# A change to a kernel

A Trainium2 kernel in Tile. Each change is traced through the code before it is run; then its result is given, and at the end why.

## The inputs

From the reference program:

~~~python
D_MODEL = 1024
BATCH = 1
SEQ = 128
DEPTH = 1
DEC_BATCH = 1
DEC_SEQ = 1024
PAST_LEN = 128
GRID_W = 64
MLA_HEADS = 8
Q_LORA = 384
KV_LORA = 256
QK_NOPE = 64
QK_ROPE = 32
V_DIM = 64
QK_SCALE = (QK_NOPE + QK_ROPE) ** -0.5
QBLK = 128
ROPE_BASE = 10000.0
HG_HEADS = 8
HG_DK = 64
HG_DV = 64
CHUNK = 16
D_FF = 2816
EPS = 1e-6
N_MOD = 9
MLA_W = MLA_HEADS * V_DIM
HG_KW = HG_HEADS * HG_DK
HG_W = HG_HEADS * HG_DV
IN_SPLITS = (Q_LORA, KV_LORA, QK_ROPE, HG_KW, HG_KW, HG_KW, HG_W, HG_W, D_MODEL, D_MODEL)
D_IN = Q_LORA + KV_LORA + QK_ROPE + 3 * HG_KW + 2 * HG_W + 2 * D_MODEL
kernel_name = "hybrid_mla_hgrn2_prefix_dit_step"
_drawn_inputs = setup_inputs
def setup_inputs(seed: int = 0) -> dict:
    key = jax.random.key(seed)
    ks = list(jax.random.split(key, 32))
    D = D_MODEL
    def nrm(shape, s=1.0):
        return s * jax.random.normal(ks.pop(), shape, jnp.float32)
    def gain(shape):
        return 1.0 + nrm(shape, 0.1)
    return {
        "x_prompt": nrm((BATCH, SEQ, D)),
        "x_sample": nrm((DEC_BATCH, DEC_SEQ, D)),
        "cache_ckv": nrm((DEC_BATCH, DEPTH, PAST_LEN, KV_LORA)),
        "cache_krope": nrm((DEC_BATCH, DEPTH, PAST_LEN, QK_ROPE)),
        "state_hgrn": nrm((DEC_BATCH, DEPTH, 2, HG_HEADS, HG_DK, HG_DV), 0.5),
        "c": nrm((DEC_BATCH, D)),
        "c_ctx": nrm((D,)),
        "w_ada": nrm((DEPTH, D, N_MOD * D), 0.5 * D ** -0.5),
        "b_ada": nrm((DEPTH, N_MOD * D), 0.01),
        "norm_g": gain((DEPTH, 3, D)),
        "ffn1_w1": nrm((DEPTH, D, D_FF), D ** -0.5),
        "ffn1_w3": nrm((DEPTH, D, D_FF), D ** -0.5),
        "ffn1_w2": nrm((DEPTH, D_FF, D), D_FF ** -0.5),
        "ffn2_w1": nrm((DEPTH, D, D_FF), D ** -0.5),
        "ffn2_w3": nrm((DEPTH, D, D_FF), D ** -0.5),
        "ffn2_w2": nrm((DEPTH, D_FF, D), D_FF ** -0.5),
        "w_in": nrm((DEPTH, D, D_IN), D ** -0.5),
        "q_norm_g": gain((DEPTH, Q_LORA)),
        "w_qb": nrm((DEPTH, Q_LORA, MLA_HEADS * (QK_NOPE + QK_ROPE)), Q_LORA ** -0.5),
        "kv_norm_g": gain((DEPTH, KV_LORA)),
        "w_kvb": nrm((DEPTH, KV_LORA, MLA_HEADS * (QK_NOPE + V_DIM)), KV_LORA ** -0.5),
        "w_up_attn": nrm((DEPTH, MLA_W, D), MLA_W ** -0.5),
        "hg_gamma": nrm((2, DEPTH + 1, HG_KW), 0.5),
        "hg_norm_g": gain((DEPTH, HG_DV)),
        "w_up_rec": nrm((DEPTH, HG_W, D), HG_W ** -0.5),
        "w_out": nrm((DEPTH, D, D), D ** -0.5),
        "final_g": gain((D,)),
    }
def setup_inputs(seed=0):
    import zlib
    import numpy as np
    out = dict(_drawn_inputs(seed))
    spreads = {}
    factors = {'cache_ckv': 8.0,
     'cache_krope': 8.0,
     'state_hgrn': 8.0,
     'b_ada': 2.716,
     'q_norm_g': 8.0,
     'w_qb': 2.747,
     'hg_norm_g': 5.551}
    for name, (base, spread) in spreads.items():
        noise = np.random.default_rng([zlib.crc32(name.encode()), seed]).standard_normal(out[name].shape)
        drawn = base * np.exp(spread * noise) if base else spread * noise
        out[name] = __import__('jax').numpy.asarray(drawn.astype(out[name].dtype))
    for name, factor in factors.items():
        out[name] = (out[name] * factor).astype(out[name].dtype)
    return out
~~~

## The kernel

This version passes the check below. Parts that the changes do not touch are left out, as marked.

~~~python
from contextlib import ExitStack
from functools import partial
from itertools import chain, islice
import concourse.bass as bass
import concourse.tile as tile
from concourse import mybir
from concourse.bass import ts
F32 = mybir.dt.float32
F32R = mybir.dt.float32r
BF16 = mybir.dt.bfloat16
U8 = mybir.dt.uint8
AF = mybir.ActivationFunctionType
ALU = mybir.AluOpType
AX = mybir.AxisListType
PSUM = bass.MemoryType.PSUM
DRAM = bass.MemoryType.DRAM
P = 128
D = 1024
# ... lines 19 to 21 left out
T = TL + TC
TW = T + 8
CW = 384
NCH = T // CW
FF = 2816
NF = FF // P
ORDER = (2, 0, 1)
FINAL = (768, 1152), (0, 512), (512, 768)
G = 32
H = 8
# ... lines 32 to 35 left out
QW = T // 4
QUARTERS = [(q * QW, (q + 1) * QW) for q in range(4)]
QS = 3, 0, 1, 2
QORDER = [QUARTERS[q] for q in QS]
# ... lines 40 to 42 left out
GROUPS = (3, 2), (7, 3), (13, 3)
# ... lines 44 to 72 left out
class Trunk:
    def __init__(self, tc, a, o):
        self.tc, self.nc, self.a, self.o = tc, tc.nc, a, o
    def run(self):
        self.part, self.mode, self.chunks, self.bg = {}, "ffn1", ORDER, iter(())
# ... lines 78 to 98 left out
    def start(self):
        nc, a, pp, fp = self.nc, self.a, self.pp, self.fp
# ... lines 101 to 127 left out
        def sums(k):
            ps = pp.tile([P, P], F32, tag="ps1", bufs=1, name="adap")
# ... lines 130 to 146 left out
        def vectors(k, row):
            ps = pp.tile([P, 2, 2], F32, tag="ps1", bufs=1, name="adat")
# ... lines 149 to 153 left out
            hi, lo = [t[:, k % 4, QW : QW + 2] for t in self.B[QS[0]][k // 4]]
# ... lines 155 to 163 left out
        def unit(j, q, k):
            (wh, wl), (xh, xl), n = ws[j], self.B[q][k // 4], cols[q]
            term = wh[:, k], wl[:, k], xh[:, k % 4, :n], xl[:, k % 4, :n]
            self.mm3(ps[j, q], [term], start=k == 0, stop=k == KT - 1, pin=pin)
        def spin(n):
            p = pp.tile([P, P], F32, tag="ps1", bufs=1, name="warm")
# ... lines 170 to 172 left out
        def stat(c):
            p = pp.tile([P, CW], F32, tag="ps1", bufs=1, name="nps")
# ... lines 175 to 190 left out
        def gate(q):
            t = self.gated[q] = self.slim("sl")
            pin(nc.vector.tensor_mul(t, ps[0, q][:, :QW], self.rs[:, slice(*QUARTERS[q])]))
# ... lines 194 to 198 left out
        ps = {u: self.bank(t, "ps", cols[u[1]]) for u, t in zip(units, homes)}
        spin(8)
        row = sums(0)
        vectors(0, row)
        spin(5)
        for k in range(KT):
            last = k == KT - 1
# ... lines 206 to 210 left out
            sq = [square(k, c, CW) for c in ORDER] if last else [square(k, v, 2 * QW) for v in range(2)]
            if k and not last:
# ... lines 213 to 217 left out
            for n, (j, q) in enumerate(order):
# ... lines 219 to 221 left out
                if not last and n == (4 if k == 0 else 1):
# ... lines 223 to 225 left out
                if last and 2 < n < 6:
# ... lines 227 to 241 left out
        self.pre = ws, (w1, self.hl(next_raw(1), [P, KT, P], nc.vector, pin))
# ... lines 243 to 284 left out
    def ffn_pools(self, st):
# ... lines 286 to 288 left out
        self.fp = st.enter_context(tc.tile_pool(name="fp", bufs=1, reuse_waits="tile"))
        self.pp = st.enter_context(tc.tile_pool(name="pp", bufs=1, space=PSUM, reuse_waits="tile"))
    def hl(self, raw, shape, eng=None, pin=lambda i: i, home=None):
        if home == "half":
            wh, wl = [[self.half(n, F32R)[:, : D // 2] for _ in range(2)] for n in ("wxh", "wxl")]
            for v in range(2):
                src = raw[:, 0, ts(v, D // 2)]
                self.nc.scalar.copy(wh[v], src)
                self.nc.gpsimd.tensor_sub(wl[v], src, wh[v])
            return wh, wl
        if home in ("pieces", "own"):
# ... lines 300 to 303 left out
            for v in range(2):
                k = slice(4 * v, 4 * v + 4)
# ... lines 306 to 324 left out
    def load_w(self, src, kt, m, pin=lambda i: i, home=None, eng=None):
        raw = self.wp.tile([P, kt, m], F32, tag="raw", bufs=2, name="raw")
        pin(self.nc.sync.dma_start(raw, src))
# ... lines 328 to 393 left out
    def rstd(self, r, ps, w=CW, out=None, pin=lambda i: i):
# ... lines 395 to 400 left out
        pin(nc.scalar.activation(r, ps, AF.Ln, bias=self.epst))
# ... lines 402 to 405 left out
    def stat(self, c, k):
        nc = self.nc
        lo, hi = span(c)
        cs, n = slice(lo, hi), hi - lo
# ... lines 410 to 418 left out
    def norm(self, c, i):
        nc = self.nc
        lo, hi = span(c)
        cs = slice(lo, hi)
# ... lines 423 to 425 left out
        last, tail = self.mode == "mix", i == 2 and c == QORDER[-1]
        if last:
# ... lines 428 to 432 left out
        for k in range(KT):
# ... lines 434 to 437 left out
            if last:
# ... lines 439 to 452 left out
            if i == 2:
                q, r, j = self.place(c)
                nc.sync.dma_start(self.hd[r, k % 4][:, 2 * (k // 4) + j], t)
                th, tl = [v[:, k % 4] for v in self.B[q][k // 4]]
# ... lines 457 to 465 left out
    def stat_end(self, c, out=None):
# ... lines 467 to 469 left out
        ps = self.pp.tile([P, hi - lo], F32, tag=self.st[0], bufs=self.st[1], name="nps")
# ... lines 471 to 477 left out
    def split(self, q, k, pin):
        nc = self.nc
        for lo, hi, s in segs(QUARTERS[q]):
            g = self.gs[:, 0, k, s : s + 1]
            xv = self.x[k][:, lo:hi]
            hv, lv = [t[:, k % 4, lo - q * QW : hi - q * QW] for t in self.B[q][k // 4]]
            pin(nc.scalar.activation(hv, xv, AF.Identity, scale=g))
            pin(nc.vector.scalar_tensor_tensor(lv, xv, g, hv, ALU.mult, ALU.subtract))
    def mm3(self, ps, terms, start=True, stop=True, pin=lambda i: i):
# ... lines 487 to 493 left out
    def dense(self, w, c, tag, bufs, m=P):
# ... lines 495 to 500 left out
    def dense_g(self, w, c, tag, bufs, m=P):
        wh, wl = w
        ps = self.pp.tile([m, CW], F32, tag=tag, bufs=bufs, name=tag)
        cs = slice(c * CW, (c + 1) * CW)
# ... lines 505 to 509 left out
    def down(self, ws, hs, gm, c, m, tag="dn", bufs=3):
        nc = self.nc
        lo, hi = span(c)
        cs = slice(lo, hi)
        ps = self.pp.tile([P, hi - lo], F32, tag=tag, bufs=bufs, name=tag)
# ... lines 515 to 532 left out
    def down_last(self, w2, fs, hs, gm, nxt, early={}):
# ... lines 534 to 547 left out
        tail = iter(())
        for c in self.chunks:
            cs = slice(*span(c))
# ... lines 551 to 560 left out
    def down_final(self, ws, hs, gm):
        nc, pin = self.nc, self.tc.keep_in_program_order
        self.lnexp()
        fin = iter(())
        for lo, hi in FINAL:
            n, first, last = hi - lo, (lo, hi) == FINAL[0], (lo, hi) == FINAL[-1]
            steps = (0, 0, 1, 0, 1, 2, 2, 0) if last else (0, 0, 1, 1, 2, 2, 2, 2)
# ... lines 568 to 572 left out
            if first:
                for m in range(3):
                    early[m] = self.pp.tile([P, n], F32, tag="dn", bufs=3, name="dn")
                    self.mm3(early[m], terms(m)[:3], stop=False, pin=pin)
            for m in range(KT):
# ... lines 578 to 580 left out
                else:
                    ps = self.pp.tile([P, n], F32, tag="dn", bufs=3, name="dn")
                    self.mm3(ps, terms(m)[:2], stop=False, pin=pin)
                    if last and m == 2:
# ... lines 585 to 594 left out
                if last and m > 3:
                    pend.append(sq)
                    if m == 4:
                        stat = self.pp.tile([P, n], F32, tag="up", bufs=3, name="nps")
# ... lines 599 to 603 left out
                if not (last and m == 2):
                    for _ in range(steps[m]):
                        next(fin, None)
            if last:
# ... lines 608 to 618 left out
    def final(self, lo, hi, pin, ps=None):
        nc, n = self.nc, hi - lo
        r = self.rs[:, lo:hi]
        if ps is None:
            ps = self.pp.tile([P, n], F32, tag="st", bufs=1, name="nps")
            pin(nc.tensor.matmul(ps, self.ones, r, start=True, stop=True))
        pin(nc.scalar.activation(r, ps, AF.Ln, bias=self.epst))
# ... lines 626 to 651 left out
    def mixer(self):
# ... lines 653 to 659 left out
        with ExitStack() as st:
            self.fp = st.enter_context(tc.tile_pool(name="hp", bufs=1, reuse_waits="tile"))
            self.pp = st.enter_context(tc.tile_pool(name="pp", bufs=1, space=PSUM, reuse_waits="tile"))
            self.st, self.nt, self.hfb = ("sm", 3), ("t", 3), 2
            self.hgrn()
        with ExitStack() as st:
            self.kp = self.fp = st.enter_context(tc.tile_pool(name="kp", bufs=1, reuse_waits="tile"))
            self.pp = st.enter_context(tc.tile_pool(name="pp", bufs=1, space=PSUM, reuse_waits="tile"))
# ... lines 668 to 670 left out
    def proj_g(self, w, c, tag="mm"):
        return self.dense_g(w, c, tag, 3 if tag == "lv" else self.mmb)
# ... lines 673 to 676 left out
    def proj_f(self, i, h, out):
# ... lines 678 to 681 left out
        for c in ORDER:
# ... lines 683 to 687 left out
            for r, o in ((slice(0, 64), 0), (slice(64, P), 1)):
# ... lines 689 to 693 left out
    def proj_q(self, i, out):
        q = out["q"] = self.tt(F32, "q")
        w = self.load_w(self.a["w_in"][i], KT, P, home="pieces" if i == 2 else "low")
        for c in ORDER:
            ps = yield from self.proj_g(w, c, "lv" if i == 2 and c != ORDER[2] else "mm")
# ... lines 699 to 703 left out
    def proj_v(self, i, out):
# ... lines 705 to 707 left out
        for c in ORDER:
            ps = yield from self.proj_g(w, c, "lv" if i == 3 and c != ORDER[0] else "mm")
# ... lines 710 to 713 left out
    def turn_v(self, out, c, t):
        pt = self.pp.tile([P, CW], F32, tag="sm", bufs=3, name="vt")
# ... lines 716 to 724 left out
    def group(self, *steps):
        for s in steps:
            if s is not None:
                next(s, None)
        later, self.later, self.soon = self.later, self.soon, []
        for f in later:
            f()
    def norm_gate(self, pair):
        nc = self.nc
        oT = pair["o"]
        assert pair["no"] == 4
        sq = self.tt(F32, "osq")[:, :T]
        nc.scalar.activation(sq, oT[:, :T], AF.Square)
        held = pair["held"] = []
        def norm():
# ... lines 740 to 742 left out
            pair["normed"] = 1
# ... lines 744 to 746 left out
    def beside(self, work, pair):
        for _ in work:
            yield
            if pair["no"] == 4 and "held" not in pair:
                self.norm_gate(pair)
    def proj_gate(self, i, p, pair):
        nc = self.nc
        if "held" not in pair:
            self.norm_gate(pair)
        oT, held = pair["o"], pair["held"]
# ... lines 757 to 767 left out
        for c in ORDER:
# ... lines 769 to 772 left out
            f = partial(put, slice(c * CW, (c + 1) * CW), s)
            if "normed" in pair:
                f()
            else:
                held.append(f)
            yield
    def proj_sg(self, j):
        w = self.load_w(self.a["w_in"][20 + j], KT, P, home="low")
        for c in ORDER:
            s = self.sigm((yield from self.proj_g(w, c)))
            self.nc.sync.dma_start(self.sg[j // KT, j % KT][:, c * CW : (c + 1) * CW], s)
            yield
    def hgrn(self):
        nc, pin = self.nc, self.tc.keep_in_program_order
        self.mmb = 2
        for tag, n in (("lv", 3), ("mm", 2), ("sm", 3)):
            self.pp.tile([P, 512], F32, tag=tag, bufs=n, name=tag)
        f32 = lambda n, sh: self.fp.tile(sh, F32, name=n)
        A, B = slice(0, 64), slice(64, P)
        self.kr = {m: f32(f"kr{m}", [P, CW]) for m in (8, 16, 32, 64)}
        self.XY = [f32(n, [P, 48, 8]) for n in "XY"]
        self.A1 = [f32(f"A1_{i}", [P, 3, G]) for i in range(2)]
        self.A2 = f32("A2", [P, 3, G])
        self.cnt, self.later, self.soon, self.due, self.sigs = 0, [], [], [], []
        heads = [{} for _ in range(H)]
        pairs = [{} for _ in range(4)]
        sgs = [self.proj_sg(j) for j in range(2 * KT)]
        def feed(h):
            p = h // 2
            r = [self.proj_f(5 * p + h % 2, h, heads[h])]
            if h % 2 == 0:
                r += [self.proj_q(5 * p + 2, pairs[p]), self.proj_v(5 * p + 3, pairs[p])]
            return r
        def scan_of(h):
            p = h // 2
            if h % 2 == 0:
                pairs[p]["o"] = self.tt(F32, "oT")
            d = heads[h]
            d["pair"] = pairs[p]
            d["h"], d["QP"], d["As"] = h, self.tt(F32, "QP"), {}
            d["Gall"] = self.fp.tile([P, 9], F32, tag="Gall", bufs=2, name="Gall")
            return d
        def work_of(h):
            p = h // 2
            work = feed(h + 1) if h + 1 < H else []
            if h and h % 2 == 0:
                work = work + [sgs.pop(), self.beside(sgs.pop(), pairs[p - 1])]
                work += [self.proj_gate(5 * p - 1, p - 1, pairs[p - 1])]
            if not h:
                work.append(fill)
            while len(work) < 4 - (h == 3) + (h == H - 1):
                work.append(sgs.pop())
            return chain(*work)
        pre = iter(())
        f, q, v = feed(0)
        def root_hook():
            next(v)
            next(self.tail)
        self.root_hook = root_hook
        for _ in range(2):
            next(f)
        next(v)
        fill = sgs.pop()
        for t in [*self.kr.values(), *self.A1, self.A2]:
            pin(nc.gpsimd.memset(t, 0.0))
        def rest():
            for g in (q, v, f, q, fill, fill, v, f, q):
                for _ in range(2):
                    yield next(g)
        for i, _ in enumerate(rest()):
            if i < 8:
                next(self.tail)
            if i == 11:
                assert next(self.tail, 1)
                for t in self.XY:
                    pin(nc.vector.memset(t[:, :, 3:4], 1.0))
                d = scan_of(0)
                pre = self.scan_pre(d, ORDER[0])
            next(pre, None)
        for _ in pre:
# ... lines 853 to 862 stand in the diff
                h1, n1 = divmod(p + 1, NCH)
                while min(heads[h1].get("nf", 0), pairs[h1 // 2].get("nq", 0)) <= n1:
                    next(work)
                if n1 == 0:
                    last, d = d, scan_of(h1)
                pre = self.scan_pre(d, ORDER[n1])
            def slots(k):
                for _ in range(k):
# ... lines 871 to 889 stand in the diff
            if i % 2 == 0 and todo:
                self.split_up(todo.pop(0))
        for p in todo:
            self.split_up(p)
        for n, _ in enumerate(self.proj_gate(19, 3, pairs[3])):
            self.tick()
            if n == 0:
                self.group()
        while self.due:
            self.tick()
    def split_up(self, p):
        nc = self.nc
        raw = self.wp.tile([P, KT, P], F32, tag="raw", bufs=2, name="raw")
        for i in range(2):
            nc.sync.dma_start(raw[:, 4 * i : 4 * i + 4], self.a["w_up"][2 * p + i][:, 4:8])
        for i, w in enumerate(self.hl(raw, [P, KT, P], home="low")):
            nc.sync.dma_start(self.wrec[p, i], w.rearrange("p k m -> p (k m)").bitcast(F32))
    def load_up(self, p):
        r = []
        for i, tag in enumerate(("wh", "wl")):
            w = self.wp.tile([P, KT, P], F32R, tag=tag, bufs=3, name=tag)
            self.nc.sync.dma_start(w.rearrange("p k m -> p (k m)").bitcast(F32), self.wrec[p, i])
            r.append(w)
        return r
    def tmp(self, n, bufs=1, sh=(P, CW)):
        return self.fp.tile(list(sh), F32, tag=n, bufs=bufs, name=n)
    def scan_pre(self, d, b):
        nc = self.nc
        fs, q, QP, hh = d["f"], d["pair"]["q"], d["QP"], d["h"] % 2
        A, B = slice(0, 64), slice(64, P)
        c0 = b * CW
        X, Y = self.XY
        tmp = self.tmp
        fv = fs[:, c0 : c0 + CW].rearrange("p (n e) -> p n e", e=8)
        kk = tmp("kk")
        nc.scalar.activation(kk[A], fs[A, c0 : c0 + CW], AF.Copy, scale=-1.0, bias=1.0)
        nc.scalar.activation(kk[B], fs[B, c0 + 1 : c0 + CW + 1], AF.Copy, scale=-1.0, bias=1.0)
        qx = tmp("qx")
        for r in (A, B):
            nc.scalar.copy(qx[r], q[64 * hh : 64 * hh + 64, c0 : c0 + CW])
        yield
        for out, pos, off, eng in ((X, (2, 1, 0), 1, nc.vector), (Y, (4, 5, 6, 7), 0, nc.gpsimd)):
            for n, o in enumerate(pos):
                ov, iv = out[:, :, o : o + 1], fv[:, :, o + off : o + off + 1]
                if n == 0:
                    nc.scalar.copy(ov, iv)
                else:
                    eng.tensor_mul(ov, iv, out[:, :, pos[n - 1] : pos[n - 1] + 1])
        nc.vector.reciprocal(Y[:, :, 0:3], X[:, :, 0:3])
        yield
        nc.vector.reciprocal(X[:, :, 4:8], Y[:, :, 4:8])
        yield
        Kb, Qb, KE = tmp("Kb", 2), tmp("Qb", 2), tmp("KE", 3)
        flat = lambda t: t.rearrange("p n e -> p (n e)")
        for r, x, y in ((A, X, Y), (B, Y, X)):
            nc.vector.tensor_mul(Kb[r], kk[r], flat(x)[r])
            nc.vector.tensor_mul(Qb[r], qx[r], flat(y)[r])
        yield
        TK, TQ, Tm = tmp("TK", 3, (P, 48)), tmp("TQ", 3, (P, 48)), tmp("T8", 3, (P, 48))
        f8 = fs[:, c0 + 8 : c0 + 8 + CW - 7 : 8]
        nc.vector.tensor_copy(TK[A], Y[A, :, 7])
        nc.vector.tensor_copy(TK[B], X[B, :, 0])
        nc.vector.tensor_mul(TQ[A], X[A, :, 0], fv[A, :, 0])
        nc.vector.tensor_mul(TQ[B], Y[B, :, 7], f8[B])
        nc.vector.tensor_mul(Tm, TK, TQ)
        e8 = lambda t: t.rearrange("p (n e) -> p n e", e=8)
        bc = lambda t, m: t.unsqueeze(2).to_broadcast([t.shape[0], t.shape[1], m])
# ... lines 957 to 964 stand in the diff
        A, B = slice(0, 64), slice(64, P)
        c0 = b * CW
        tmp = self.tmp
        if b == ORDER[0]:
            d["dS"] = self.fp.tile([P, 9, 64], F32, tag="dS", bufs=2, name="dS")
            S = d["S"] = self.fp.tile([P, 8, 64], F32, tag="S", bufs=2, name="S")
            nc.sync.dma_start(S[A, 0], self.a["state"][d["h"], 0])
            nc.sync.dma_start(S[B, 7], self.a["state"][d["h"], 1])
        dS = d["dS"]
        A1, A2 = self.A1[self.cnt % 2], self.A2
        self.cnt += 1
        Kb, Qb, KE, Tm = d["pre"]
        Af = d["As"][b] = tmp("Af", 6, (P, 3, P))
        bc = lambda t, m: t.unsqueeze(2).to_broadcast([t.shape[0], t.shape[1], m])
        qp = QP[:, c0 : c0 + CW]
        lv = lambda: self.pp.tile([P, 3, 64], F32, tag="lv", bufs=3, name="lv")
        mb = lambda i: self.mask[:, i].unsqueeze(1).to_broadcast([P, 3, G])
        def products(parts, k, q, blocks):
            for j in range(3):
                kj, qj = k[:, ts(j, P)], q[:, ts(j, P)]
                for ki, qi in blocks:
                    for r, ps in parts:
                        n = qi.stop - qi.start
# ... lines 988 to 1004 stand in the diff
            if m >= G:
                blocks = [(slice(u, u + m), slice(u + m, u + 2 * m)) for u in range(0, P, 2 * m)]
                blocks = [c for k, q in blocks for c in ((k, q), (q, k))]
            products([(slice(0, P), ps)], self.kr[m], qp, blocks)
            if m >= G:
                for k, q in blocks:
                    nc.scalar.copy(Af[k, :, q], ps[k, :, :m])
            tv = Tm.rearrange("p (n h) -> p n h", h=2)
            tL, tR = tv[:, :, 0], tv[:, :, 1]
            Tn = Gall[:, 3 * b : 3 * b + 3] if m == 64 else tmp(f"T{2 * m}", 3, (P, CW // (2 * m)))
            for r, eng, t, side, tt in (
                (A, nc.vector, KE, 0, tR),
                (B, nc.vector, KE, 1, tL),
                (A, nc.gpsimd, qp, 1, tL),
                (B, nc.vector, qp, 0, tR),
            ):
                v = hm(t, m)[r, :, side]
# ... lines 1022 to 1028 stand in the diff
                Ad = tmp("Ad", 2, (P, 3, G))
                nc.vector.tensor_add(Ad, A1, A2)
                for u, _ in diag:
                    nc.scalar.copy(Af[u, :, u], Ad[u])
            Tm = Tn
            yield
        pt = self.pp.tile([P, 3, P], F32, tag="sm", bufs=3, name="kt")
        for j in range(3):
            nc.tensor.transpose(pt[:, j], KE[:, ts(j, P)], self.ident)
        kT = tmp("kT", 2, (P, 3, P))
        nc.scalar.copy(kT, pt)
        yield
        V = d["pair"]["V"]
        assert d["pair"]["nv"] > ORDER.index(b)
        pd = self.pp.tile([P, 3, 64], F32, tag="sm", bufs=3, name="dS")
        for j in range(3):
            for r in (A, B):
                v = V[:, (3 * b + j) * P + 64 * hh : (3 * b + j) * P + 64 * hh + 64]
                nc.tensor.matmul(pd[r, j], kT[:, j, r], v, start=True, stop=True)
        nc.scalar.copy(dS[:, 3 * b : 3 * b + 3], pd)
    def scan_out(self, d):
        nc = self.nc
        h, V, QP, Gall, S, dS = d["h"], d["pair"]["V"], d["QP"], d["Gall"], d["S"], d["dS"]
        A, B = slice(0, 64), slice(64, P)
        nc.sync.dma_start(self.o["st"][h], dS[:, 8])
        for j in range(7):
            for r, s0, s1, g in ((A, j, j + 1, j), (B, 7 - j, 6 - j, 7 - j)):
                nc.vector.scalar_tensor_tensor(S[r, s1], S[r, s0], Gall[r, g : g + 1], dS[r, g], ALU.mult, ALU.add)
        yield
        off = 64 * (h % 2)
        r = slice(off, off + 64)
        for pairs, lows, highs in (((3, 4), (2, 5)), (2, 4), (4, 6)), (((1, 6), (0, 7), (8,)), (0, 2), (6, 9)):
            po = self.pp.tile([P, 3, P], F32, tag="sm", bufs=3, name="po")
            at = lambda t: po[A, t - lows[0]] if t < lows[1] else po[B, t - highs[0]]
            for pair in pairs:
                for t in pair:
                    w = V[:, t * P + off : t * P + off + 64]
                    nc.tensor.matmul(at(t), w, d["As"][t // 3][:, t % 3], start=True, stop=(t == 8))
                for t in pair:
                    if t < 8:
                        nc.tensor.matmul(at(t), S[:, t], QP[:, ts(t, P)], start=False, stop=True)
            for half, (t0, t1) in ((A, lows), (B, highs)):
                pv = po[half, : t1 - t0].rearrange("p a b -> p (a b)")
                nc.scalar.copy(d["pair"]["o"][r, t0 * P : t1 * P], pv)
            d["pair"]["no"] = d["pair"].get("no", 0) + 1
            yield
    def rec_norm(self, c, oT, sq, table):
        nc = self.nc
        cs = slice(c * CW, (c + 1) * CW)
        ps = self.pp.tile([P, CW], F32, tag="sm", bufs=3, name="ops")
        nc.tensor.matmul(ps, self.onesb, sq[:, cs], start=True, stop=True)
        self.rstd(sq[:, cs], ps, pin=lambda i: self.roots.append(self.behind(i, table)))
        nc.vector.scalar_tensor_tensor(oT[:, cs], oT[:, cs], self.hg, sq[:, cs], ALU.mult, ALU.mult)
    def attn(self):
        nc, a, tc = self.nc, self.a, self.tc
        self.mmb = 3
        A, R, R1 = slice(0, 64), slice(64, 96), slice(64, 97)
        f32 = lambda n, sh, dt=F32: self.fp.tile(sh, dt, name=n)
        self.behind(self.lnexp(), *self.sigs[-12:])
        for tag, n in (("mx", 2), ("av", 2), ("tr", 1)):
            self.pp.tile([P, 512], F32, tag=tag, bufs=n, name=tag)
        ck = [(f32(f"ckh{i}", [P, T], F32R), f32(f"ckl{i}", [P, T], F32R)) for i in range(2)]
        ckc = f32("ckc", [P, 2, P])
        ktc = [f32(f"ktc{i}", [96, P]) for i in range(4)]
        with tc.tile_pool(name="np", bufs=1, reuse_waits="tile") as self.fp:
            rope = self.tt(F32, "rope")[:, :TL]
            nc.sync.dma_start(rope, a["rope"])
            krf = self.fp.tile([96, 2, P], F32, name="krf")
            cst = self.fp.tile([P, T], F32, tag="nt", bufs=2, name="cst")[:, : 2 * P]
            cst = cst.rearrange("p (a b) -> p a b", a=2)
            nc.sync.dma_start(cst, a["ckvT"])
            krs = [f32("krh", [P, T], F32R), f32("krl", [P, T], F32R)]
            nc.vector.memset(krs[0][96:97].bitcast(F32), 1.0)
            nc.vector.memset(krs[1][96:97].bitcast(F32), 0.0)
            nc.sync.dma_start(krf[R, 0], a["krT"])
            nc.vector.tensor_copy(krs[0][R, TL:T], krf[R, 0])
            nc.vector.tensor_sub(krs[1][R, TL:T], krf[R, 0], krs[0][R, TL:T])
            for i in range(2):
                nc.scalar.copy(ck[i][0][:, TL:T], cst[:, i])
                nc.gpsimd.tensor_sub(ck[i][1][:, TL:T], cst[:, i], ck[i][0][:, TL:T])
# ... lines 1109 to 1116 left out
            def put_q(i, c, t):
                cs = slice(c * CW, (c + 1) * CW)
# ... lines 1119 to 1128 left out
            prev = iter(())
# ... lines 1130 to 1138 left out
            nc.sync.dma_start(self.o["kr"], krf[R, 1])
# ... lines 1140 to 1148 left out
        with tc.tile_pool(name="ap", bufs=1, reuse_waits="tile") as self.fp:
            self.heads(qn, ck, ckc, KT_, ktc, rope, kv[1], sums)
    def heads(self, qn, ck, ckc, KT_, ktc, rope, w0, sums):
# ... lines 1152 to 1185 left out
        pre = self.preload()
        for h in range(H):
            p = h // 2
            last = h == H - 1
            odd = h % 2
            more = 2 * p + 2 < H
            side = [
                [] if last or not h else [queries(h + 1)],
                ([(values if odd else keys)(p + 1)] if more else []) + [ctx(h)],
            ]
            for j in range(2):
                rm = rowmax(h, 1) if not j else iter(()) if last else rowmax(h + 1, 0)
                sd = weave(side[j])
                for t, _ in enumerate(self.block(h, j, Q[h % 2], kset(h), vset(h))):
# ... lines 1200 to 1202 left out
                    if not more:
                        next(pre, None)
                for _ in chain(rm, sd):
                    pass
        for _ in pre:
# ... lines 1208 to 1210 left out
    def normed(self, i0, n, ones, gain, put):
        nc = self.nc
        ws = [self.load_w(self.a["w_in"][i0 + i], KT, P) for i in range(n)]
        def unit(c):
# ... lines 1215 to 1224 left out
            ps = self.pp.tile([P, CW], F32, tag="mx", bufs=2, name="nps")
# ... lines 1226 to 1234 left out
    def rope_key(self, rope, krs, krf, ktc):
        nc = self.nc
        A, R = slice(0, 64), slice(64, 96)
# ... lines 1238 to 1242 left out
        def unit(c):
            t = self.fp.tile([64, CW], F32, tag="krt", bufs=1, name="krt")
            cs = slice(c * CW, (c + 1) * CW)
            ps = self.pp.tile([P, CW], F32, tag="mm", bufs=self.mmb, name="mm")
# ... lines 1247 to 1276 left out
    def rec_sums(self):
# ... lines 1278 to 1280 left out
        for m in range(KT):
# ... lines 1282 to 1285 left out
            for v in range(2):
                c = ts(v, QW)
                ps = self.pp.tile([P, QW], F32, tag="av", bufs=2, name="ues")
# ... lines 1289 to 1294 left out
    def preload(self):
        nc = self.nc
        for k in (4, 5, 6, 7, 0, 1, 2):
# ... lines 1298 to 1303 left out
            for c in range(NCH):
                cs = slice(c * CW, (c + 1) * CW)
# ... lines 1306 to 1319 left out
    def load_up_all(self, m):
# ... lines 1321 to 1324 left out
        for i, w in enumerate((wh, wl)):
            src = self.wrec[m // 2, i][:, 512 * (m % 2) : 512 * (m % 2) + 512]
            pin(nc.sync.dma_start(w[:, 4:8].rearrange("p k m -> p (k m)").bitcast(F32), src))
# ... lines 1328 to 1338 left out
    def load_kv(self, src):
        raw = self.wp.tile([P, 2, P], F32, tag="raw", bufs=2, name="raw")
        self.nc.sync.dma_start(raw, src)
# ... lines 1342 to 1353 left out
    def values(self, p, ck, ckc, V, vc, w=None, tag=("mx", 2)):
# ... lines 1355 to 1357 left out
        ps = self.pp.tile([P, P], F32, tag=tag[0], bufs=tag[1], name="vps")
# ... lines 1359 to 1362 left out
        for c in range(NCH):
            cs = slice(c * CW, (c + 1) * CW)
            ps = self.pp.tile([P, CW], F32, tag=tag[0], bufs=tag[1], name="vps")
# ... lines 1366 to 1369 left out
            pt = self.pp.tile([P, CW], F32, tag=tag[0], bufs=tag[1], name="vpt")
# ... lines 1371 to 1376 left out
    def keys(self, p, ck, ckc, KT_, ktc, w=None, tag=("mx", 2)):
        nc = self.nc
        raw, wh, wl = w or self.load_kv(self.a["w_kn"][p])
        A = slice(0, 64)
        for c in range(NCH):
            cs = slice(c * CW, (c + 1) * CW)
            ps = self.pp.tile([P, CW], F32, tag=tag[0], bufs=tag[1], name="kps")
            self.mm3(ps, [(wh[:, i], wl[:, i], ck[i][0][:, cs], ck[i][1][:, cs]) for i in range(2)])
            for i in range(2):
                pv = ps[64 * i : 64 * i + 64]
                nc.scalar.copy(KT_[i][0][A, cs], pv)
                nc.vector.tensor_sub(KT_[i][1][A, cs], pv, KT_[i][0][A, cs])
            yield
        ps = self.pp.tile([P, P], F32, tag=tag[0], bufs=tag[1], name="kps")
        for i in range(2):
            nc.tensor.matmul(ps, raw[:, i], ckc[:, i], start=(i == 0), stop=(i == 1))
        for i in range(2):
            nc.scalar.copy(ktc[i][A], ps[64 * i : 64 * i + 64])
        yield
    def queries(self, h, qn, rope, q, qcs, tag=("mx", 2)):
        nc = self.nc
        A, R = slice(0, 64), slice(64, 96)
# ... lines 1399 to 1407 left out
        for c in ORDER:
            cs = slice(c * CW, (c + 1) * CW)
            ps = self.pp.tile([P, CW], F32, tag=tag[0], bufs=tag[1], name="qps")
            self.mm3(ps, [(w[0][:, i], w[1][:, i], qn[i][0][:, cs], qn[i][1][:, cs]) for i in range(3)])
            for lo, hi, g in segs(c):
                v = slice(lo - c * CW, hi - c * CW)
# ... lines 1414 to 1416 left out
                nc.scalar.copy(qh[A, lo:hi], ps[A, v])
                nc.vector.tensor_sub(ql[A, lo:hi], ps[A, v], qh[A, lo:hi])
# ... lines 1419 to 1428 left out
    def rowmax(self, q, kt, j):
        nc = self.nc
        mx = self.fp.tile([P, 4, 3], F32, tag="mx3", bufs=2, name="mx3")
        for qi in range(4):
            qs = ts(4 * j + qi, P)
            for c in range(NCH):
                ps = self.pp.tile([P, CW], F32, tag="mx", bufs=2, name="mps")
# ... lines 1436 to 1440 left out
        pt = self.pp.tile([1, 512], F32, tag="tr", bufs=1, name="mtr")
# ... lines 1442 to 1445 left out
    def av(self):
# ... lines 1447 to 1456 left out
        A, B = (slice(0, 64), slice(64, P)) if o == 0 else (slice(64, P), slice(0, 64))
        ob = self.fp.tile([P, 512], F32, tag="ob", bufs=1, name="ob")
        r = self.fp.tile([P, 512], F32, tag="rc", bufs=1, name="rc")
        nc.scalar.activation(r[A], po[B], AF.Ln)
        nc.scalar.activation(r[A], r[A], AF.Exp, scale=-1.0)
        nc.vector.scalar_tensor_tensor(ob[A], po[B], -1.0, r[A], ALU.mult, ALU.mult)
        nc.vector.tensor_mul(r[A], po[A], r[A])
        nc.vector.scalar_tensor_tensor(ob[A], ob[A], 2.0, r[A], ALU.add, ALU.mult)
        self.put_oat(h, A, ts(j, 512), ob[A])
    def block(self, h, j, q, kt, V):
        nc = self.nc
        qh, ql = q
        R = slice(0, 97)
        qs = ts(j, 512)
        po = self.pp.tile([P, 512], F32, tag="av", bufs=2, name="po")
        for t in range(9):
            ks = ts(t, P)
            ps = self.pp.tile([P, 512], F32, tag="mm", bufs=self.mmb, name="sps")
# ... lines 1475 to 1482 left out
            eng = nc.vector if t % 3 == 2 or (h == H - 1 and j and t % 2) else nc.gpsimd
# ... lines 1484 to 1488 left out
    def head_ctx(self, h, qc, ktc, Vc):
        nc = self.nc
        r = slice(64 * (h % 2), 64 * (h % 2) + 64)
        ps = self.pp.tile([P, P], F32, tag="tr", bufs=1, name="sps")
        nc.tensor.matmul(ps, qc, ktc, start=True, stop=True)
        sm = lambda t: self.fp.tile([P, 1], F32, tag=t, bufs=1, name=t)
        nm, sums = sm("nm"), sm("sums")
        Pt = self.fp.tile([P, P], F32, tag="pc", bufs=1, name="pc")
        nc.vector.tensor_reduce(nm, ps, AX.X, ALU.max, negate=True)
        nc.scalar.activation(Pt, ps, AF.Exp, bias=nm, accum_out=sums)
# ... lines 1499 to 1501 left out
        pt = self.pp.tile([P, P], F32, tag="tr", bufs=1, name="ptc")
# ... lines 1503 to 1505 left out
        po = self.pp.tile([64, P], F32, tag="tr", bufs=1, name="poc")
        nc.tensor.matmul(po, Vc[:, r], Pt, start=True, stop=True)
        nc.scalar.copy(Pt[r], po)
        self.put_oat(h, r, slice(TL, T), Pt[r])
# ... lines 1510 to 1516 left out
    def bank(self, tag, name, n=QW):
        return self.pp.tile([P, n], F32, tag=tag, bufs=3 if tag in ("up", "dn") else 1, name=name)
    def merge(self):
# ... lines 1520 to 1525 left out
        gates, parts = [], iter([(m, c) for m in range(KT) for c in (QORDER if m else first)])
        def load_g(n=1):
            for m, c in islice(parts, n):
                g = self.half("g").rearrange("p (i n) -> p i n", i=2)
                pin(nc.sync.dma_start(g, self.sg[:, m, :, slice(*c)].rearrange("i p n -> p i n")))
# ... lines 1531 to 1540 left out
        def up(m):
# ... lines 1542 to 1545 left out
            for n, c in enumerate(QORDER if m else first):
                cs = slice(*c)
# ... lines 1548 to 1585 left out
    def alloc_b(self, l):
# ... lines 1587 to 1589 left out
        self.B = [[(new(q, "bh"), new(q, "bl")) for _ in range(2)] for q in range(4)]
        self.hd = self.dp.tile([2, 4, P, 4, QW], F32, name=f"hd{l}")
    def whole(self):
        nc = self.nc
        for k in range(KT):
# ... lines 1595 to 1599 left out
            for r in range(2):
                for j, q in enumerate(PAIRS[r]):
                    nc.sync.dma_start(self.hd[r, k % 4][:, 2 * (k // 4) + j], t[:, slice(*QUARTERS[q])])
            yield
    def rewrite(self, q):
# ... lines 1605 to 1607 left out
        for h in (1,) if j else (0, 1):
            for v in range(2):
                t = self.half("hb").rearrange("p (k n) -> p k n", k=2)
                nc.sync.dma_start(t, self.hd[r, 2 * v : 2 * v + 2][:, :, 2 * h + j].rearrange("k p n -> p k n"))
                hi, lo = [w[:, 2 * v : 2 * v + 2, :QW] for w in self.B[q][h]]
                nc.scalar.copy(hi, t)
                nc.vector.tensor_sub(lo, t, hi)
    def sums(self):
        nc = self.nc
        self.X = [{}, {}]
        for r, (q0, q1) in enumerate(PAIRS):
# ... lines 1619 to 1622 left out
            X[1], X[2], X[3] = self.B[q0][0], self.B[q0][1], self.B[q1][1]
# ... lines 1624 to 1631 left out
        for n, (r, k) in enumerate(steps):
            X = self.X[r]
            B = [v[:, j * QW : (j + 1) * QW] for v in t for j in range(2)]
# ... lines 1635 to 1638 left out
            nc.vector.tensor_sub(S[0], B[1], B[0])
            nc.vector.tensor_sub(S[2], B[3], B[1])
            nc.vector.tensor_sub(S[1], B[3], S[0])
            nc.vector.tensor_sub(S[3], B[2], S[1])
# ... lines 1643 to 1650 left out
    def put(self, dst, src):
        self.nc.sync.dma_start(dst, src)
    def plain_block(self, l, f, ws, after):
# ... lines 1654 to 1659 left out
        for j, q in order:
# ... lines 1661 to 1664 left out
            else:
                ps = self.bank("up", "ps", n)
                for h in range(2):
                    xh, xl = self.B[q][h]
# ... lines 1669 to 1677 left out
            if j == 0:
# ... lines 1679 to 1681 left out
                else:
                    if not early:
                        nc.vector.tensor_mul(s[q], ps[:, :QW], self.rs[:, slice(*QUARTERS[q])])
# ... lines 1685 to 1689 left out
            else:
                if l:
                    nc.vector.tensor_mul(s[q], ps, s[q])
                else:
                    t = self.fp.tile([P, CW], F32, tag="hf", bufs=self.hfb, name="hf")[:, :QW]
                    nc.vector.tensor_mul(t, ps[:, :QW], self.rs[:, slice(*QUARTERS[q])])
                    for lo, hi, g in segs(QUARTERS[q]):
                        v = slice(lo - q * QW, hi - q * QW)
# ... lines 1698 to 1703 left out
    def fast_ops(self, l, fs):
        nc = self.nc
        raws, n = [None, None], 0
        def load(f, i):
            t = raws[i] = self.wp.tile([P, 2, 512], F32, tag="raw", bufs=2, name="raw")
            for v, (j, h) in enumerate((((0, 0), (1, 0)), ((1, 1), (0, 1)))[i]):
                src = self.a["w13"][l, f, j][:, 4 * h : 4 * h + 4].rearrange("p k m -> p (k m)")
                nc.sync.dma_start(t[:, v], src)
# ... lines 1712 to 1714 left out
        for j, f in enumerate(fs):
            (a11, a21), (a22, a12) = [(t[:, 0], t[:, 1]) for t in raws]
            s1, s2 = [self.half("ws")[:, :512] for _ in range(2)]
            src = {1: a11, 6: s2, 7: a21, 5: s1, 2: a12, 4: a22, 3: a12}
            pre = {
# ... lines 1720 to 1723 left out
            for i in PRODUCTS:
                for o, x, y, op in pre.get(i, ()):
# ... lines 1726 to 1731 left out
                nc.scalar.copy(wh, src[i])
                nc.vector.tensor_sub(wl, src[i], wh)
# ... lines 1734 to 1736 left out
    def fast_block(self, f, r):
# ... lines 1738 to 1744 left out
        for i in PRODUCTS:
# ... lines 1746 to 1751 left out
            for k in range(4):
                for v, (w, x) in enumerate(((wh, xh), (wh, xl), (wl, xh))):
                    first = home == i and k == 0 and v == 0
                    last = k == 3 and v == 2
                    nc.tensor.matmul(ps, w[:, k], x[:, k, :QW], start=first, stop=last, skip_group_check=home != i)
# ... lines 1757 to 1821 left out
    def down_ops(self, w2):
# ... lines 1823 to 1827 left out
        def load(u, key):
# ... lines 1829 to 1834 left out
            if key in (1, 5, 3):
# ... lines 1836 to 1838 left out
                if key == 1:
                    src = rows_of(f, n, 0, m)
                else:
                    src = self.wsum[j : j + n][:, :, m, {5: 1, 3: 3}[key]].rearrange("k p d -> p k d")
                nc.sync.dma_start(t, src)
                nxt[u, key] = t
            elif key == 6:
                t = part(self.wp.tile([P, 1024], F32, tag="raw", bufs=2, name="raw"), 2)
                for v, kind in enumerate((2, 0)):
                    src = rows_of(f, n, 0, 4 * v + m)
                    if not own:
                        src = self.wsum[j : j + n][:, :, m, kind].rearrange("k p d -> p k d")
                    nc.sync.dma_start(t[:, v], src)
# ... lines 1852 to 1860 left out
        for u, (g, n, m) in enumerate(units):
            load(u + 1, 6)
            load(u + 1, 2)
            if g == len(GROUPS) - 1 and m:
# ... lines 1865 to 1869 left out
                pre = {
# ... lines 1871 to 1875 left out
            else:
                pre = {}
            for i in PRODUCTS:
                for o, x, y, op in pre.get(i, ()):
                    nc.gpsimd.tensor_tensor(o, x, y, op)
                src = nxt.pop((u, i))
# ... lines 1882 to 1884 left out
                nc.scalar.copy(wh, src)
                nc.vector.tensor_sub(wl, src, wh)
# ... lines 1887 to 1912 left out
    def down_sweep(self, g, m, X, ops, made, gm, S, after):
        nc = self.nc
        n = GROUPS[g][1]
        first, last = g == 0, g == len(GROUPS) - 1
        banks = {}
        def add(mi, q, src, new=None):
            for lo, hi, s in segs(QUARTERS[q]):
                xv, v = self.x[mi][:, lo:hi], slice(lo - q * QW, hi - q * QW)
                if first and new and mi % 4 == 3:
                    if new == "act":
                        nc.scalar.activation(xv, src[:, v], AF.Identity, scale=self.modt[:, gm, mi, s : s + 1])
                    else:
                        nc.vector.tensor_scalar(xv, src[:, v], self.modt[:, gm, mi, s : s + 1], None, ALU.mult)
                    continue
                nc.vector.scalar_tensor_tensor(xv, src[:, v], self.modt[:, gm, mi, s : s + 1], xv, ALU.mult, ALU.add)
        for i in PRODUCTS:
            wh, wl = made.pop(0)
            for r, (q0, q1) in enumerate(PAIRS):
# ... lines 1931 to 1942 left out
                elif i in (1, 6):
                    nc.vector.tensor_add(ps if i == 6 and last else u, ps, u)
                    if i == 6 and last:
# ... lines 1946 to 1958 left out
    def down_fast(self, w2, X, xg, ops, made, load_x, load_h, split_h, gm, nxt):
# ... lines 1960 to 1963 left out
        for g, (f, n) in enumerate(GROUPS):
            new = {} if g else X
            last = g == len(GROUPS) - 1
            for m in range(KT // 2):
                if m == 2 and not last:
# ... lines 1969 to 1974 left out
                def after():
# ... lines 1976 to 1981 left out
                    if m == KT // 2 - 1 and not last or g and not m:
                        for _ in range(2):
                            next(xg, None)
                    if m == KT // 2 - 1 and not last:
                        pass
                    elif last:
# ... lines 1988 to 2011 left out
    def ffn_fast(self, l, gm, nxt):
# ... lines 2013 to 2020 left out
        sums, ops, made = iter(()), iter(()), []
        steps = iter(()) if l else self.whole()
        for f in range(plain):
            ws = self.pre[f] if l == 0 and f < 2 else [
# ... lines 2025 to 2049 left out
        self.B = None
# ... lines 2051 to 2082 left out
        sums = self.pair_weights(w2) if l else iter(())
# ... lines 2084 to 2149 left out
def layout(inp):
    import numpy as np
    f = lambda n: np.asarray(inp[n])
    tiles = lambda w: np.ascontiguousarray(
        w.reshape(w.shape[0] // P, P, -1, P).transpose(2, 1, 0, 3)
    )
# ... lines 2156 to 2159 left out
    gam = f("hg_gamma").reshape(2, 2, H, 64)
    a["vecs"] = np.concatenate(
        [
# ... lines 2163 to 2168 left out
            gam[:, 0].transpose(0, 2, 1).reshape(P, H),
            gam[:, 1].transpose(0, 2, 1).reshape(P, H),
# ... lines 2171 to 2182 left out
    qc, kvc, kr, hq, hff, hfb, hi, hgt, ga, gr = [wi[:, o[i] : o[i + 1]] for i in range(10)]
# ... lines 2184 to 2192 left out
    a["w_kr"] = np.concatenate([kr, kr[:, swap]], 1).reshape(KT, P, 64).transpose(1, 0, 2)
    wq = f("w_qb")[0].reshape(384, H, 96)
    wq = np.concatenate([wq, wq[:, :, 64:][:, :, swap]], 2)
    a["w_qb"] = wq.reshape(3, P, H, P).transpose(2, 1, 0, 3)
    wk = f("w_kvb")[0].reshape(2, P, H, 2, 64)
# ... lines 2198 to 2224 left out
    same = lambda b: s // b == t // b
# ... lines 2226 to 2228 left out
_OUTS = {
    "yT": (KT, P, T),
    "ckv": (P, 2, P),
    "kr": (32, P),
    "st": (H, P, 64),
}
def kernel(**inputs):
# ... lines 2236 to 2251 left out
    return (
# ... lines 2253 to 2255 left out
        c(g["kr"].T[None, None]),
        c(g["st"].reshape(H, 2, 64, 64).transpose(1, 0, 2, 3)[None, None]),
    )
~~~

## The check

Each version is built for the chip and then run in the instruction-level simulator with its race detector on. The run must end, and the outputs must be finite and agree with the reference within bounds. A version can fail by a data race, a semaphore race, a deadlock, NaN or inf, wrong values, a read of memory that it has not written, or a refusal by the build. The simulator fills memory that was never written with NaN and refuses most reads of bytes that still belong to an earlier tile. Tile gives a tile its slot at its first write; tiles of one tag take their slots in the order in which the code first writes them, while other ready work may be reordered; a deadlock over slots is found when the kernel is built. The race detector takes semaphore waits and drains, with what follows from them, as order. Queue order serves between TensorE's matmuls and transposes, except in the row-tile case below; on another engine it does not order a compute instruction's write after an earlier compute instruction's read, whatever the distance. It also counts as data races, when nothing orders them, two engines on one PSUM bank and 32-partition quadrant, reads included; two matmuls from different row tiles of one tiling mode into one bank and quadrant; and two Pool instructions in which different Q7 cores both read or both write the same 16 partitions, the cores being counted from each operand's start partition. A wait on an engine's compute instruction covers its earlier compute instructions. Most reads of SBUF or PSUM bytes last written under another tensor's name are refused, padding included.

## Change 1, to the kernel above

~~~diff
--- before.py
+++ after.py
@@ -853,10 +853,10 @@
             pass
         self.group()
         work = chain.from_iterable(map(work_of, range(H)))
-        old = cur = out = last = None
-        for p in range(H * NCH + 1):
+        older = old = cur = out = last = None
+        for p in range(H * NCH + 2):
             h, n = divmod(p, NCH)
-            old, cur, pre = cur, None, iter(())
+            older, old, cur, pre = old, cur, None, iter(())
             if h < H:
                 cur = self.scan_lev(d, ORDER[n])
             if p + 1 < H * NCH:
@@ -871,19 +871,16 @@
                     next(work, None)
                     next(pre, None)
                     self.tick()
-            self.group(old, cur)
-            slots(3)
-            self.group(old, cur, old, out)
-            slots(2 + p % 2)
-            self.group(cur, out, old)
+            self.group(older, old, cur)
             out = None
-            if p and n == 0:
+            if p > 1 and n == 1:
                 out = self.scan_out(last if h < H else d)
                 next(out)
-            slots(2)
+            slots(4)
+            self.group(out, old, cur, out, old)
+            slots(3 + p % 2)
             for _ in pre:
                 pass
-        self.group(out, out)
         todo = list(range(KT // 2))
         for i, _ in enumerate(work):
             self.tick()
@@ -957,8 +954,13 @@
         qp = QP[:, c0 : c0 + CW]
         nc.vector.tensor_tensor(e8(KE), e8(Kb), bc(TK, 8), ALU.mult)
         nc.gpsimd.tensor_tensor(e8(qp), e8(Qb), bc(TQ, 8), ALU.mult)
+        self.key_half(KE, 8)
         d["pre"] = Kb, Qb, KE, Tm
         yield
+    def key_half(self, KE, m):
+        kr, src = [t.rearrange("p (n h m) -> p n h m", h=2, m=m) for t in (self.kr[m], KE)]
+        for r, side in ((slice(0, 64), 0), (slice(64, P), 1)):
+            self.nc.scalar.copy(kr[r, :, side], src[r, :, side])
     def scan_lev(self, d, b):
         nc = self.nc
         QP, hh, Gall = d["QP"], d["h"] % 2, d["Gall"]
@@ -988,17 +990,12 @@
                         nc.tensor.matmul(ps[ki, j, :n], kj[r, ki], qj[r, qi], start=True, stop=True)
         diag = [slice(u, u + G) for u in range(0, P, G)]
         diag = list(zip(diag, diag))
-        pair = (A, lv()), (B, lv())
+        both = self.pp.tile([P, 2, 3, 64], F32, tag="lv", bufs=3, name="lv")
+        pair = (A, both[:, 0]), (B, both[:, 1])
         products(pair, Kb, Qb, diag)
         for dst, mi, (_, ps) in zip((A1, A2), (0, 1), pair):
             nc.vector.copy_predicated(dst, mb(mi), ps[:, :, :G])
         hm = lambda t, m: t.rearrange("p (n h m) -> p n h m", h=2, m=m)
-        def key_half(m):
-            kr = self.kr[m]
-            nc.scalar.copy(hm(kr, m)[A, :, 0], hm(KE, m)[A, :, 0])
-            nc.scalar.copy(hm(kr, m)[B, :, 1], hm(KE, m)[B, :, 1])
-        key_half(8)
-        yield
         for li, m in enumerate((8, 16, 32, 64)):
             ps = lv()
             blocks = diag
@@ -1022,7 +1019,7 @@
                 eng.tensor_tensor(v, v, bc(tt[r], m), ALU.mult)
             nc.vector.tensor_mul(Tn, tL, tR)
             if m < 64:
-                key_half(2 * m)
+                self.key_half(KE, 2 * m)
             if m < G:
                 nc.vector.copy_predicated(A1, mb(2 + li), ps[:, :, :G])
             if m == 16:
~~~

### Trace

1. The hunks, in order.
- Hunk 1: a third generator `older`; the loop runs `H * NCH + 2` = 26 trips. With `QW = T // 4` and `FINAL` ending at 1152, T = 1152 and NCH = 3.
- Hunk 2: three `group` calls become two; `scan_out` is created at `n == 1`; the closing `self.group(out, out)` goes. Touches, among others, tags "lv", "sm", "KE", "Af", "kT", "dS", "S" and the `QP` tiles.
- Hunk 3: `scan_pre` calls `self.key_half(KE, 8)`, which writes `self.kr[8]`; `key_half` becomes a method.
- Hunk 4: two `lv()` tiles become one tile `both`, [P, 2, 3, 64] fp32, tag "lv"; the first `yield` of `scan_lev` goes.
- Hunk 5: the call site of `key_half` for kr[16], kr[32], kr[64].

2. Steps of `scan_lev` after the change: s1 = pair products and level 8; s2 = level 16; s3 = level 32; s4 = level 64; s5 = transposes and kT; s6 = the dS matmuls, ending the generator. For the chunk started at trip p: first group of p gives s1, second group gives s2 (order `out, old, cur, out, old`). At p+1, as `old`: s3 in the first group, s4 and s5 in the second. At p+2, as `older`: s6. All six steps run. The last chunk starts at p = 23 and gets s6 at p = 25, the last trip.

3. `scan_out` needs the state chain and two output steps. Head 0's third chunk starts at p = 2 and gets s6 at p = 4 in the first group; `p > 1 and n == 1` holds at p = 4, right after. `last` became head 0 at p = 2 (n1 == 0) and changes next at p = 5. The two `out` entries of the second group run both output steps. At p = 25, h = 8, n = 1, `d` is head 7, and both steps run in that trip, so the removed closing group leaves nothing undone.

4. Does `self.kr[8]` get overwritten too early? The write for chunk p+1 sits in the last step of `scan_pre`, which runs in `slots` after the first group of trip p, where s1 of chunk p read kr[8]. Write follows read in trace order and Tile tracks that. kr[16] is written in s1 and read in s2 of the same trip. kr[32] is written in s2 at p and read in s3 at p+1's first group, before s2 of chunk p+1. kr[64] is written in s3 and read in s4. For the first chunk, the gpsimd memset of `self.kr.values()` is traced before `rest()` starts `scan_pre`. Each read sees its own chunk's keys.

5. A1, A2 and `d["pre"]`. `A2` is a single tile, written in s1 and read by `tensor_add(Ad, A1, A2)` at m == 16, that is s2, the same trip. The next write is s1 at p+1. `d["pre"]` is read at s1, in the first group, before `slots` lets the next `scan_pre` replace it; the previous trip drained `pre`. These close.

6. The shape of `both`. 2 × 3 × 64 × 4 B = 1536 B per partition, under the 2048 B of a bank; the tag was sized by `self.pp.tile([P, 512], F32, tag=tag, ...)`. So `both` is one bank: `both[:, 0]` is bytes 0 to 767, `both[:, 1]` bytes 768 to 1535. Every matmul has `start=True, stop=True` and nothing accumulates, so cleared written-bits lose no data. The readers `ps[:, :, :G]` are VectorE reads of columns the four diagonal blocks wrote on all 128 partitions. Operand legality and coverage hold.

7. Who writes that bank? In `products`:
`for r, ps in parts:` then `nc.tensor.matmul(ps[ki, j, :n], kj[r, ki], qj[r, qi], start=True, stop=True)`.
By hand, p = 0, j = 0, ki = qi = 0:32:
- r = A: operands `Kb[0:64, 0:32]`, `Qb[0:64, 0:32]`, start partition 0, 64 rows; output `both[0:32, 0, 0, :32]`.
- r = B: operands `Kb[64:128, 0:32]`, `Qb[64:128, 0:32]`, start partition 64; output `both[0:32, 1, 0, :32]`.
The Trainium skill, "TensorE: Matmul & The Clock Gate", states that the row tile position comes from the operands' start partition and the column position from the output's. These are tiles (0, 0) and (64, 0), both 64 rows by 32 columns: one tiling mode, two row tiles. Both outputs lie in partitions 0 to 31 of the same bank. The pattern repeats for ki = 32:64, 64:96, 96:128 and each j: 12 such adjacent pairs per chunk.

8. Is there an order between the two? The Trainium skill, "PSUM — Partial Sum Buffer", states that different row tiles may not access one bank at the same time, that software has to synchronise them, and that two such writes into one bank and quadrant raise the collision error; different columns of the bank do not help. The two matmuls are neighbours on the TensorE queue with no printed wait between them; their outputs are disjoint bytes, so no data dependency joins them. Tile gives these two TensorE instructions queue order only, and the check does not accept queue order across row tiles of one tiling mode in one bank and quadrant. A wait for Kb or Qb in front of the second waits on VectorE, not on the first matmul. Before the change each of `(A, lv()), (B, lv())` was its own live tile, hence its own bank; that separation is what hunk 4 removes. The check names exactly this case a data race, and it arises at s1 of p = 0.

9. Could a slot deadlock stop the build first? Counts against `bufs`:
- "KE", 3: chunk p's KE is last read in s5 at p+1; KE of p+2 is written in trip p+1. Chunks p, p+1, p+2 make three.
- "kT", 2: written at s5 (p+1), read at s6 (p+2, first group), before the next s5.
- "Af", 6: head 0's three are read at p = 4's second group; by then chunks 3 and 4 are written, five live.
- "dS" and "S", 2: head 2's are first written from p = 6 on, after head 0's output at p = 4.
- "lv", 3: in `scan_lev` each tile's readers are traced inside its own step, and the pair products and level 8 now take two tiles in place of three.
- "sm", 3: `po`, `pt`, `pd` are each read within their step.
- "T8", "T16" and the like are read one step after their write.
The buffer counts behind `self.tt` for "QP", "oT", f, q and V are left out. `scan_of(2)` runs at p = 5, after head 0's output is traced; its QP write follows that.

10. The asserts. `pair["no"] == 4` is reached at p = 7 for pair 0, one trip later than a start at n == 0. `proj_gate` follows `feed(3)`, one `sgs` and `beside`; feed(2), three projections, must be consumed first, and its yield counts are left out. `nv > ORDER.index(b)` is now tested later. The printed lines show no failing assert.

11. Weighing. The new pipeline, the `kr` moves and the printed slot counts close. An assert or slot cycle at build time stays possible only through unprinted lines. The shared bank in `both` is a conflict on every schedule, from the first chunk. The run should stop with a data race between the A and B row-tile matmuls in the "lv" bank.

Verdict before the run: it fails with a data race (chance of passing: 5 in 100).

### Result

The version failed with a data race.

~~~text
PsumBankConflict: PSUM bank conflict (core 0): PE WRITE(lv_9564) and the earlier PE WRITE(lv_9564) both use PSUM bank 2, partitions 0-31, and nothing orders them: the earlier instruction is PE instruction #5796 and engine PE is only synchronized with PE instructions through #5723. PSUM collision: two Tensor Engine matmuls from different row tiles (stationary operands at SBUF partitions 0 and 64, tiling mode 64x32) write the same PSUM bank quadrant (partitions 0-31 and 0-31) without ordering. The PE array runs different row tiles of one tiling mode concurrently; on trn2 this is NRT error 1004 (PSUM_COLLISION) at 4 or more fp32 columns per matmul and silently wrong sums at 1-2 columns.
Prior Instruction I-9565 :  PE Matmult out=[dt.float32@lv_9564_set:[[384, 32], [1, 32]]] in=[dt.float32@Qb_9497_set:[[384, 64], [1, 32]], dt.float32@Kb_9496_set:[[384, 64], [1, 32]]] start_tensor_calc=True stop_tensor_calc=True tile_size=(64, 32) tile_position=(0, 0) 
Current Instruction I-9566 :  PE Matmult out=[dt.float32@lv_9564_set+192:[[384, 32], [1, 32]]] in=[dt.float32@Qb_9497_set+24576:[[384, 64], [1, 32]], dt.float32@Kb_9496_set+24576:[[384, 64], [1, 32]]] start_tensor_calc=True stop_tensor_calc=True tile_size=(64, 32) tile_position=(64, 0) 
~~~

## Trying a fix

Step 7 of the trace found it: the pair from `products`, tile positions (0, 0) and (64, 0) at size (64, 32), is I-9565 and I-9566, both writing lv_9564 in PSUM bank 2, partitions 0-31. Engine PE is ordered only through #5723, short of #5796. The halves need separate live tiles.

~~~diff
--- before.py
+++ after.py
@@ -991,6 +991,5 @@
         diag = [slice(u, u + G) for u in range(0, P, G)]
         diag = list(zip(diag, diag))
-        both = self.pp.tile([P, 2, 3, 64], F32, tag="lv", bufs=3, name="lv")
-        pair = (A, both[:, 0]), (B, both[:, 1])
+        pair = (A, lv()), (B, lv())
         products(pair, Kb, Qb, diag)
         for dst, mi, (_, ps) in zip((A1, A2), (0, 1), pair):
~~~

The A and B products now write two live tiles of tag "lv", so two banks, and no two row tiles share one. Step s1 takes three "lv" tiles against bufs=3, all read within the step; later tiles wait for those reads. PSUM stays at 3 + 2 + 3 = 8 banks. The later `scan_out`, the moved kr[8] write and the fewer groups were never checked to the end, so a left-out ordering edge is the main risk. Chance of passing: 83 in 100.

The patched version passed the check.

The passing run confirms that separate tiles for the A and B products remove the row-tile conflict, and that no further fault followed it in the simulator; the patched version was not run on a chip. The patch cures the fault and adds no wait by hand. It gives up the shared bank, so s1 takes three "lv" tiles, where the failing version took two (in the first kernel a `yield` stood between the pair's two tiles and the one of level 8); the rescheduled loop and the `key_half` move stay.

## Why change 1 failed

The deciding rule is that two row tiles of one tiling mode must not write one PSUM bank and quadrant unordered. It comes from the message and from the Trainium skill, "PSUM — Partial Sum Buffer". Before the change, `(A, lv()), (B, lv())` gave each row tile its own bank.

On a chip, both sources give error 1004 at 32 fp32 columns per matmul (not run).

The trace in hindsight. Steps 7 and 8 decided it, and both hold. Step 10 is wrong where it puts `pair["no"] == 4` one trip later than with the start at n == 0: the first kernel ran only the state chain of head 1 at p = 6 and both output steps at p = 7, so it too reached 4 at p = 7. Steps 9 and 10 rested in part on left-out lines (buffer counts behind `self.tt`, yield counts of the projections). The result settles the build: it finished, so no slot cycle or assert fired. The patched version keeps the rescheduled loop and the `key_half` move, and its pass bears out steps 2 to 5 in the simulator.

To carry over. When two PSUM tiles are merged into one bank, list the matmuls that write each part and compare their operands' start partitions. Different row tiles of one tiling mode need separate banks for the same output quadrant, even when their columns are disjoint, unless something orders them.
